# A change to a kernel

A Trainium2 kernel in raw Bass. Each change is traced through the code before it is run; then its result is given, and at the end why.

## The inputs

From the reference program:

~~~python
D_MODEL = 1024
BATCH = 1
SEQ = 128
DEPTH = 1
DEC_BATCH = 1
DEC_SEQ = 512
PAST_LEN = 128
GRID_W = 64
D_RNN = D_MODEL
RNN_HEADS = 16
RNN_BLOCK = D_RNN // RNN_HEADS
RG_CONV_W = 4
RG_C = 8.0
D_CONV = D_MODEL
CONV_K = 31
N_EXPERTS = 16
EC_CAPACITY = 2
D_FF_E = 2 * D_MODEL
D_IN = D_RNN + 2 * D_CONV + 2 * D_MODEL
EPS = 1e-6
kernel_name = 'hybrid_rglru_conformer_ecmoe_diffusion_step'
_drawn_inputs = setup_inputs
def setup_inputs(seed: int = 0) -> dict:
    key = jax.random.key(seed)
    ks = jax.random.split(key, 32)
    f32 = jnp.float32
    nrm = lambda k, shape, s: jax.random.normal(k, shape, f32) * s
    u = jax.random.uniform(ks[12], (DEPTH, 2, D_RNN), f32, minval=0.9, maxval=0.999)
    a0 = u ** (1.0 / RG_C)
    lam = jnp.log(a0) - jnp.log1p(-a0)
    return {
        'x_prompt': nrm(ks[0], (BATCH, SEQ, D_MODEL), 1.0),
        'x_sample': nrm(ks[1], (DEC_BATCH, DEC_SEQ, D_MODEL), 1.0),
        'state_rglru': nrm(ks[2], (DEC_BATCH, DEPTH, 2, D_RNN), 0.5),
        'c': nrm(ks[3], (DEC_BATCH, D_MODEL), 1.0),
        'c_ctx': nrm(ks[4], (D_MODEL,), 1.0),
        'norm1_g': 1.0 + nrm(ks[5], (DEPTH, D_MODEL), 0.02),
        'norm2_g': 1.0 + nrm(ks[6], (DEPTH, D_MODEL), 0.02),
        'w_mod': nrm(ks[7], (DEPTH, D_MODEL, 6 * D_MODEL), 0.5 * D_MODEL ** -0.5),
        'b_mod': nrm(ks[8], (DEPTH, 6 * D_MODEL), 0.01),
        'w_in': nrm(ks[9], (DEPTH, D_MODEL, D_IN), D_MODEL ** -0.5),
        'rnn_conv_w': nrm(ks[10], (DEPTH, RG_CONV_W, D_RNN), RG_CONV_W ** -0.5),
        'rnn_conv_b': nrm(ks[11], (DEPTH, D_RNN), 0.01),
        'rnn_gate_w': nrm(ks[13], (DEPTH, 2, 2, RNN_HEADS, RNN_BLOCK, RNN_BLOCK), RNN_BLOCK ** -0.5),
        'rnn_gate_b': nrm(ks[14], (DEPTH, 2, 2, D_RNN), 0.01),
        'rnn_lambda': lam,
        'w_rnn_out': nrm(ks[15], (DEPTH, D_RNN, D_MODEL), D_RNN ** -0.5),
        'conv_dw_w': nrm(ks[16], (DEPTH, CONV_K, D_CONV), CONV_K ** -0.5),
        'conv_dw_b': nrm(ks[17], (DEPTH, D_CONV), 0.01),
        'conv_ln_g': 1.0 + nrm(ks[18], (DEPTH, D_CONV), 0.02),
        'conv_ln_b': nrm(ks[19], (DEPTH, D_CONV), 0.01),
        'w_conv_out': nrm(ks[20], (DEPTH, D_CONV, D_MODEL), D_CONV ** -0.5),
        'w_out': nrm(ks[21], (DEPTH, D_MODEL, D_MODEL), D_MODEL ** -0.5),
        'w_router': nrm(ks[22], (DEPTH, D_MODEL, N_EXPERTS), D_MODEL ** -0.5),
        'w_e1': nrm(ks[23], (DEPTH, N_EXPERTS, D_MODEL, D_FF_E), D_MODEL ** -0.5),
        'w_e3': nrm(ks[24], (DEPTH, N_EXPERTS, D_MODEL, D_FF_E), D_MODEL ** -0.5),
        'w_e2': nrm(ks[25], (DEPTH, N_EXPERTS, D_FF_E, D_MODEL), D_FF_E ** -0.5),
        'final_norm_g': 1.0 + nrm(ks[26], (D_MODEL,), 0.02),
    }
def setup_inputs(seed=0):
    import zlib
    import numpy as np
    out = dict(_drawn_inputs(seed))
    spreads = {}
    factors = {'norm1_g': 5.482,
     'norm2_g': 8.0,
     'rnn_gate_b': 8.0,
     'conv_dw_b': 8.0,
     'conv_ln_g': 8.0,
     'conv_ln_b': 8.0,
     'final_norm_g': 2.781}
    for name, (base, spread) in spreads.items():
        noise = np.random.default_rng([zlib.crc32(name.encode()), seed]).standard_normal(out[name].shape)
        drawn = base * np.exp(spread * noise) if base else spread * noise
        out[name] = __import__('jax').numpy.asarray(drawn.astype(out[name].dtype))
    for name, factor in factors.items():
        out[name] = (out[name] * factor).astype(out[name].dtype)
    return out
~~~

## The kernel

This version passes the check below. Parts that the changes do not touch are left out, as marked.

~~~python
from contextlib import ExitStack
import concourse.bass as bass
from concourse import mybir
P = 128
D = 1024
KD = D // P
NP, NS = 128, 512
N = NP + NS
NT = N // P
HALF = N // 2
GRID_W = 64
GRID_H = NS // GRID_W
TAPS4 = 4
TAPS31 = 31
MID = TAPS31 // 2
E = 16
FF = 2 * D
KF = FF // P
CAP_P = 2 * NP // E
CAP_S = 2 * NS // E
CAP = CAP_S + CAP_P
# ... lines 22 to 27 stand in the diff
ALU = mybir.AluOpType
ACT = mybir.ActivationFunctionType
AX = mybir.AxisListType
F32 = mybir.dt.float32
F32R = mybir.dt.float32r
U32 = mybir.dt.uint32
C_BMOD, C_N1, C_N2, C_LNG, C_LNB, C_TAB = 0, 48, 56, 64, 72, 80
G_STATE, G_RCB, G_CDB, G_RCW, G_GB, G_LAM, G_CDW, G_NLAM = 0, 2, 3, 4, 8, 12, 14, 45
NG = 47
NCOLS = C_TAB + 8 * NG
SLOT = 4096
NSLOT = 6
# ... lines 40 to 43 left out
class Steps:
    def __init__(self, eng, sem):
        self.eng, self.sem, self.n = eng, sem, 0
    def did(self, ins):
        ins.then_inc(self.sem, 1)
        self.n += 1
    def wait(self, back=0):
        if self.n > back:
            self.eng.wait_ge(self.sem, self.n - back)
    def restart(self):
        self.wait()
# ... lines 55 to 70 left out
def trunk_layer(nc, a):
# ... lines 72 to 85 left out
    xn_dram = nc.dram_tensor("xn_dram", [N, D], F32, kind="Internal").ap()
    acc_dram = nc.dram_tensor("acc_dram", [N, D], F32, kind="Internal").ap()
    with ExitStack() as ctx:
        place = {}
        def sb(name, shape, dt=F32):
            place[name] = -(-nc.sbuf_base // 32) * 32
            return ctx.enter_context(nc.sbuf_tensor(name, shape, dt))
        def rounded(name, under, at, *shape):
            return nc.alloc_sbuf_tensor_at(name, [P, *shape], F32R, offset=place[under] + 4 * at)
        def sem(name):
            return ctx.enter_context(nc.semaphore(name))
        ring = sb("ring", [P, NSLOT * SLOT])
        uT = sb("uT", [P, KD, N])
        xr = sb("xr", [P, NT, D])
# ... lines 100 to 103 left out
        gw = sb("gw", [P, 2, 4, P])
        cols = sb("cols", [P, NCOLS])
        cur = sb("cur", [P, NG, 2])
        cur_taps = sb("cur_taps", [P, G_RCW + 1 - G_RCB, 2])
        modc = sb("modc", [P, 48, 2])
        a1 = sb("a1", [P, KD, 2])
        a2 = sb("a2", [P, KD, 2])
        ident = sb("ident", [P, P])
        ones = sb("ones", [P, P])
        vecs = sb("vecs", [P, 4, P])
        c_rows = sb("c_rows", [2 * KD, P])
        mod_tiles = sb("mod_tiles", [4 * 16, P])
        silu_c = sb("silu_c", [P, KD, 4])
        silu_parts = sb("silu_parts", [P, KD, 4], F32R)
        sp = sb("sp", [P, 5, 16])
        ln_sq = sb("ln_sq", [P, 2, N])
        last = sb("last", [P, 2, KD])
        last_t = sb("last_t", [16, P])
        wr = sb("wr", [P, KD, E])
# ... lines 123 to 132 stand in the diff
        idx_s = sb("idx_s", [CAP, 1], U32)
        ps = ctx.enter_context(nc.psum_tensor("ps", [P, 8, 512], F32))
        turned_merged = ps[:, 5:7, :].rearrange("p b c -> p (b c)")[:, 0:N]
        def flat(t):
            return t[:, :, :].rearrange("p a b -> p (a b)")
        ya_f, cu_f = flat(ya), flat(cu)
        def slot(s, n=1):
            return ring[:, s * SLOT:(s + n) * SLOT]
        def temps(at, *shape):
# ... lines 142 to 144 left out
            v = ring[:, TEMPS + at:TEMPS + at + n]
# ... lines 146 to 150 left out
        at = 0
        lr_r = temps(at, 2, 2, LX)
        lr_i = temps(at + 4 * LX, 2, 2, LX)
        lr_a = temps(at + 8 * LX, 2, 2, LX)
        lr_q = temps(at + 12 * LX, 2, 2, LX)
        at = 16 * LX
        glu = temps(at, 2, N)
# ... lines 158 to 167 stand in the diff
        u_hi = rounded("u_hi", "xr", 0, KD, N)
        u_lo = rounded("u_lo", "uT", 0, KD, N)
        m_lo = rounded("m_lo", "uT", 0, KD, N)
        a_lo = rounded("a_lo", "ring", WA_OFF, 3, KD, 256)
        a_hi = [rounded(f"a_hi{n}", "ring", c, KD, 256) for n, c in enumerate((6 * D, 22 * D))]
        ya_lo = rounded("ya_lo", "ya", 0, KD, N)
        yb_lo = rounded("yb_lo", "cu", 0, KD, N)
        xn2 = ring[:, at + 2 * NT * D:at + 3 * NT * D].rearrange("p (t d) -> p t d", t=NT)
        b_raw = ring[:, 2 * D:6 * D].rearrange("p (n k c) -> p n k c", n=4, k=2)
        b_lo = rounded("b_lo", "ring", 2 * D, 4, 2, 512)
        b_hi = [rounded(f"b_hi{n}", "ring", c, 2, 512) for n, c in enumerate((0, D, 6 * D, 7 * D))]
# ... lines 179 to 181 left out
        mod_lo = rounded("mod_lo", "ring", 0, 4, 2, 2 * D)
        mod_hi = rounded("mod_hi", "ring", 4 * SLOT, 2, 2, 2 * D)
# ... lines 184 to 190 left out
        xe = ya_f[0:CAP, D:2 * D]
# ... lines 192 to 205 left out
        wr_loaded = sem("wr_loaded")
# ... lines 207 to 238 left out
        gate_done = sem("gate_done")
# ... lines 240 to 286 left out
        x2_ready = sem("x2_ready")
        ssq2_ready = sem("ssq2_ready")
        ms2_ready = sem("ms2_ready")
        root2_ready = sem("root2_ready")
        r2_ready = sem("r2_ready")
        xn2_ready = sem("xn2_ready")
        rows_stored = sem("rows_stored")
        vt_turned = sem("vt_turned")
# ... lines 295 to 302 stand in the diff
        soft_turned = sem("soft_turned")
        top_ready = sem("top_ready")
        top_turned = sem("top_turned")
        idx_ready = sem("idx_ready")
        w_loaded = [sem(f"w_loaded{s}") for s in range(NSLOT)]
        unit_hi = sem("unit_hi")
        unit_split = sem("unit_split")
# ... lines 310 to 314 left out
        xe_loaded = sem("xe_loaded")
# ... lines 316 to 330 left out
        dve_step = sem("dve_step")
# ... lines 332 to 361 left out
        def _(eng):
# ... lines 363 to 369 left out
            def load_a(i, kind):
                eng.dma_start(wa(kind), w_in[:, :, bass.ds(i * 256 + kind * D, 256)]).then_inc(wa_loaded[kind], 16)
# ... lines 372 to 379 left out
            for t in range(NT):
                eng.dma_start(xr[:, t, :], x_prompt if t == 0 else x_sample[t - 1]).then_inc(x_loaded, 16)
            eng.dma_start(wr[:, :, :], w_router).then_inc(wr_loaded, 16)
# ... lines 383 to 389 left out
            with eng.Fori(0, 3) as i:
# ... lines 391 to 393 left out
                eng.wait_ge(gate_done, i * 8 + 8)
# ... lines 395 to 398 left out
            for q in range(36):
# ... lines 400 to 404 left out
                if q == 20:
# ... lines 406 to 413 left out
                    eng.dma_start(bias2, a["b_mod"][0:1, 5 * D:6 * D].broadcast_to([CAP, D])).then_inc(slot_rows_loaded, 16)
                for t in {32: (0,), 33: (1,), 34: (2,), 35: (3, 4)}.get(q, ()):
                    eng.dma_start(xr[:, t, :], x_prompt if t == 0 else x_sample[t - 1]).then_inc(x_reloaded, 16)
# ... lines 417 to 421 left out
            for part in range(2):
                eng.dma_start(g1b[:, part, :], mod_rows[part:part + 1, 2 * D:3 * D].broadcast_to([P, D])).then_inc(rows_loaded, 16)
            eng.dma_start(bias1, a["b_mod"][0:1, 2 * D:3 * D].broadcast_to([P, D])).then_inc(rows_loaded, 16)
# ... lines 425 to 435 left out
            eng.wait_ge(vt_turned, NT)
            eng.wait_ge(rows_stored, 16 * 2 * NT)
            load_chunk(0, 4)
            load_chunk(0, 5)
            eng.dma_start(gf, a["final_norm_g"].rearrange("(o d) -> o d", o=1).broadcast_to([P, D])).then_inc(gf_loaded, 16)
# ... lines 441 to 454 left out
            eng.wait_ge(scattered, 16 * E)
            for t in range(NT):
                eng.dma_start(xr[:, t, :], acc_dram[P * t:P * t + P, :]).then_inc(fin_loaded[t], 16)
            for t in range(NT):
                eng.wait_ge(out_ready, t + 1)
                eng.dma_start(a["y_prompt"][0] if t == 0 else a["y_sample"][0].rearrange("(t p) d -> t p d", p=P)[t - 1],
                              xr[:, t, :]).then_inc(out_stored, 16)
# ... lines 462 to 464 left out
        def _(eng):
# ... lines 466 to 468 left out
            step.wait()
# ... lines 470 to 473 left out
            eng.memset(gw[:, :, :, :], 0.0).then_inc(consts_ready, 1)
            def vec_in(rows, tile, src):
                n = src.shape[0]
                eng.dma_start(vecs[rows:rows + n, tile, :], src).then_inc(vec_loaded, 16)
# ... lines 478 to 495 left out
                eng.dma_start(mod_rows[:, i * (2 * D):(i + 1) * (2 * D)], mod_row).then_inc(mod_row_stored, 16)
            with eng.Fori(0, 4) as i:
                for n in range(4):
                    t, d = n // 2, n % 2
                    eng.wait_ge(gate_sig, i * 8 + (2 * n + 2))
                    eng.wait_ge(xc_ready, i * 2 + (t + 1))
                    eng.tensor_tensor(lr_i[:, t, d, :], lr_i[:, t, d, :], xc[:, t, :], ALU.mult).then_inc(ix_ready, 1)
# ... lines 503 to 508 stand in the diff
                eng.indirect_dma_start(out=xe, out_offset=None, in_=xn_dram,
                                       in_offset=bass.IndirectOffsetOnAxis(ap=idx_g[:, 0:1], axis=0))\
# ... lines 511 to 517 stand in the diff
                eng.wait_ge(xe_loaded, i * 16 + 16)
                gather(i + 1)
                step.did(eng.tensor_copy(idx_s[:, :], idx_t[:, bass.ds(i, 1)]))
                step.wait()
                eng.wait_ge(ye_ready, i + 1)
                eng.indirect_dma_start(out=acc_dram, out_offset=bass.IndirectOffsetOnAxis(ap=idx_s[:, 0:1], axis=0),
                                       in_=ye, in_offset=None, compute_op=ALU.add).then_inc(scattered, 16)
# ... lines 525 to 527 left out
        def _(eng):
            for at, c in ((0, a["c_ctx"]), (KD, a["c"][0])):
                eng.dma_start(c_rows[at:at + KD, :], c.rearrange("(r p) -> r p", p=P)).then_inc(c_loaded, 16)
# ... lines 531 to 534 left out
            step.wait()
            eng.activation(silu_parts[:, :, 0:2].rearrange("p k s -> p s k"), silu_c[:, :, 0:2].rearrange("p k s -> p s k"), ACT.Copy).then_inc(silu_ready, 1)
# ... lines 537 to 543 left out
            def mod_sums(i):
# ... lines 545 to 549 left out
                eng.activation(mod_row.rearrange("s (b c) -> s b c", b=4), ps[0:4, b:b + 4, :], ACT.Copy).then_inc(mod_row_ready, 1)
# ... lines 551 to 555 left out
            for t in range(NT):
                if t:
                    eng.wait_ge(ssq_ready, t)
                eng.activation(xn1[:, t, :], xr[:, t, :], ACT.Square, accum_out=rstat[:, 0, t:t + 1]).then_inc(ssq_ready, 1)
            eng.wait_ge(ms_ready, 1)
            eng.activation(rstat[:, 2, :], rstat[:, 1, :], ACT.Sqrt).then_inc(root_ready, 1)
# ... lines 562 to 564 left out
            for t in range(NT):
                eng.activation(xn1[:, t, :], xr[:, t, :], ACT.Copy, scale=rstat[:, 3, t:t + 1]).then_inc(xn1_ready, 1)
            mod_high(6)
            def ut_part(k):
                eng.wait_ge(xt_turned, k + 1)
                eng.activation(uT[:, k, 0:NP], ps[:, 2 * (k % 2) + 1, 0:NP], ACT.Identity,
                               scale=a1[:, k, 0:1], bias=modc[:, k, 0:1]).then_inc(ut_prompt, 1)
# ... lines 572 to 581 left out
            for h in range(2):
                eng.activation(u_hi[:, 4 * h:4 * h + 4, :], uT[:, 4 * h:4 * h + 4, :], ACT.Copy).then_inc(u_hi_ready, 1)
# ... lines 584 to 586 left out
            step.wait()
            eng.activation(sp[:, 1, :], sp[:, 0, :], ACT.Exp, scale=-1.0).then_inc(exp_lam_ready, 1)
# ... lines 589 to 591 left out
            def a_high(i, kind, first=False):
# ... lines 593 to 597 left out
                eng.activation(a_hi[kind % 2][:, :, :], wa(kind), ACT.Copy).then_inc(a_hi_ready, 1)
# ... lines 599 to 606 left out
            def piece_high(q):
# ... lines 608 to 612 left out
                eng.activation(b_hi[q % 4][:, :, :], b_raw[:, q % 4, :, :], ACT.Copy).then_inc(piece_hi, 1)
# ... lines 614 to 621 left out
            def first_tap(i):
                eng.wait_ge(taps_ready, i + 1)
                eng.wait_ge(xr_copied, i * 2 + 2)
                for t in range(2):
                    eng.activation(xc[:, t, :], xpad[:, t, 0:LX], ACT.Identity, scale=cur_taps[:, G_RCW - G_RCB, t:t + 1],
                                   bias=cur_taps[:, 0, t:t + 1]).then_inc(tap0_ready, 1)
            def act_channels(i, final):
# ... lines 629 to 639 left out
                for n in range(8):
# ... lines 641 to 643 left out
                    eng.wait_ge(gate_done, i * 8 + (n + 1))
                    eng.activation(dst, ps[:, b:b + 2, 0:LX // 2], ACT.Sigmoid,
                                   bias=cur[:, G_GB + 2 * d + g, t:t + 1]).then_inc(gate_sig, 1)
                eng.wait_ge(gate_sig, i * 8 + 8)
                for n in range(4):
# ... lines 649 to 651 left out
                    step.wait(1)
# ... lines 653 to 682 left out
            def yb_high(k0, k1):
                for k in range(k0, k1):
                    eng.wait_ge(ln_scaled, k + 1)
                    for out in (y_hi, cu):
                        ins = eng.activation(out[:, k, :], cu[:, k, :], ACT.Silu, scale=cols[:, C_LNG + k:C_LNG + k + 1],
                                             bias=cols[:, C_LNB + k:C_LNB + k + 1])
# ... lines 689 to 692 left out
            for h in range(2):
                eng.activation(y_hi[:, 4 * h:4 * h + 4, :], ya[:, 4 * h:4 * h + 4, :], ACT.Copy).then_inc(y_hi_ready, 1)
# ... lines 695 to 721 left out
            def merged_high(k):
                eng.wait_ge(mt_turned, k + 1)
                eng.activation(m_hi[:, k, :], turned_merged, ACT.Copy).then_inc(mt_hi_ready, 1)
            for k in range(4):
                merged_high(k)
                piece_high(32 + k)
            merged_high(4)
            piece_high(36)
            merged_high(5)
            merged_high(6)
            piece_high(37)
# ... lines 733 to 767 stand in the diff
                    if free is not None:
                        eng.wait_ge(unit_used, units(*free, half))
                    eng.activation(w_hi[m % 2][:, 2 * half:2 * half + 2, :], chunk(m)[:, 2 * half:2 * half + 2, :],
                                   ACT.Copy).then_inc(unit_hi, 1)
            def hi_xe(n):
                eng.wait_ge(xe_modulated, n)
                eng.activation(xe_hi[:, :, :], xeT[:, :, :], ACT.Copy).then_inc(xe_hi_ready, 1)
# ... lines 775 to 778 left out
            def hi_h(i, half):
                eng.wait_ge(h_turned, i * 2 + (half + 1))
                eng.activation(h_hi[:, 8 * half:8 * half + 8, :].rearrange("p (b k) c -> p b (k c)", b=2),
                               ps[:, 6:8, 0:4 * CAP], ACT.Copy).then_inc(h_hi_ready, 1)
# ... lines 783 to 797 left out
            eng.wait_ge(rows_stored, 16 * 2 * NT)
# ... lines 799 to 805 left out
            for t in range(NT + 1):
                if t < NT:
# ... lines 808 to 810 left out
                    eng.activation(xn1[:, t % 2, :], xr[:, t, :], ACT.Square, accum_out=rstat[:, 0, t:t + 1]).then_inc(fin_ssq, 1)
                if t:
                    eng.wait_ge(fin_ms, t)
                    eng.activation(rstat[:, 2, t - 1:t], rstat[:, 1, t - 1:t], ACT.Sqrt).then_inc(fin_root, 1)
        @block.vector
        def _(eng):
            step = Steps(eng, dve_step)
            def inverse_root(ssq_sem, n, ms_sem, root_sem, t0, t1):
                eng.wait_ge(ssq_sem, n)
                eng.tensor_scalar(rstat[:, 1, t0:t1], rstat[:, 0, t0:t1], 1.0 / D, EPS, ALU.mult, ALU.add).then_inc(ms_sem, 1)
            def mod_low(n):
                for half in range(2):
                    eng.wait_ge(mod_hi_ready, n + half + 1)
                    eng.tensor_tensor(mod_lo[:, n % 4, half, :], slot(n % 4)[:, 2 * D * half:2 * D * half + 2 * D],
                                      mod_hi[:, n // 2 % 2, half, :].bitcast(F32), ALU.subtract).then_inc(mod_split, 1)
            def mod_columns(i):
# ... lines 827 to 830 left out
                step.wait()
# ... lines 832 to 842 left out
            eng.tensor_tensor(silu_parts[:, :, 2:4].rearrange("p k s -> p s k"), silu_c[:, :, 0:2].rearrange("p k s -> p s k"),
                              silu_parts[:, :, 0:2].bitcast(F32).rearrange("p k s -> p s k"), ALU.subtract).then_inc(silu_split, 1)
# ... lines 845 to 850 left out
            eng.reciprocal(rstat[:, 3, :], rstat[:, 2, :]).then_inc(r_ready, 1)
# ... lines 852 to 864 left out
            for h in range(2):
                eng.wait_ge(u_hi_ready, h + 1)
                eng.tensor_tensor(u_lo[:, 4 * h:4 * h + 4, :], uT[:, 4 * h:4 * h + 4, :], u_hi[:, 4 * h:4 * h + 4, :].bitcast(F32),
                                  ALU.subtract).then_inc(u_split, 1)
# ... lines 869 to 873 left out
            step.wait()
            step.did(eng.reciprocal(poly, s2))
            step.wait()
# ... lines 877 to 917 left out
            def dve_channels(i, final):
# ... lines 919 to 959 left out
                for n in range(4):
                    t, d = n // 2, n % 2
                    eng.wait_ge(decay_sq, i * 4 + (n + 1))
                    eng.scalar_tensor_tensor(out=lr_q[:, t, d, :], in0=lr_q[:, t, d, :], scalar=1.0, in1=lr_r[:, t, d, :],
                                             op0=ALU.add, op1=ALU.mult).then_inc(in_sq, 1)
# ... lines 965 to 971 left out
                step.wait()
# ... lines 973 to 981 left out
                step.wait()
# ... lines 983 to 988 left out
                eng.tensor_copy(last[:, 1, bass.ds(i * 2, 2)], lr_r[:, :, 1, 0]).then_inc(lru_done, 1)
# ... lines 990 to 996 left out
            def centre(k0, k1):
                for k in range(k0, k1):
                    eng.tensor_tensor(cu[:, k, :], cu[:, k, :], ln_mu, ALU.add).then_inc(ln_centred, 1)
            def yb_low(k0, k1):
                for k in range(k0, k1):
                    eng.wait_ge(yb_hi_ready, k + 1)
                    eng.tensor_tensor(yb_lo[:, k, :], cu[:, k, :], y_hi[:, k, :].bitcast(F32), ALU.subtract).then_inc(yb_split, 1)
            def merge_tiles(g):
                order = MERGES.index(g)
                rows = gate_rows2 if g == 3 else gate_rows
                for t in range(NT):
# ... lines 1008 to 1011 left out
                    if g < 4:
                        eng.tensor_tensor(m, rows[t], ps[:, tile_bank(n), :], ALU.mult).then_inc(m_ready, 1)
                    else:
                        step.did(eng.tensor_tensor(rows[t], rows[t], ps[:, tile_bank(n), :], ALU.mult))
                        step.wait()
                        eng.tensor_tensor(m, m, rows[t], ALU.add).then_inc(m_ready, 1)
            piece_low(7)
            for h in range(2):
                eng.wait_ge(y_hi_ready, h + 1)
                eng.tensor_tensor(ya_lo[:, 4 * h:4 * h + 4, :], ya[:, 4 * h:4 * h + 4, :], y_hi[:, 4 * h:4 * h + 4, :].bitcast(F32),
                                  ALU.subtract).then_inc(y_split, 1)
# ... lines 1023 to 1028 left out
            step.wait()
# ... lines 1030 to 1043 left out
            for g in range(3, 7):
# ... lines 1045 to 1047 left out
                if g == 3:
                    step.wait()
                    for k in range(KD):
                        eng.tensor_tensor(cu[:, k, :], cu[:, k, :], ln_rs, ALU.mult).then_inc(ln_scaled, 1)
# ... lines 1052 to 1058 left out
            def merged_low(k):
                eng.wait_ge(mt_hi_ready, k + 1)
                eng.tensor_tensor(m_lo[:, k, :], turned_merged, m_hi[:, k, :].bitcast(F32), ALU.subtract).then_inc(mt_split, 1)
            for k in range(4):
# ... lines 1063 to 1065 left out
                piece_low(32 + k)
                if k == 0:
                    eng.wait_ge(slot_rows_loaded, 16 * 7)
                    step.did(eng.tensor_tensor(g2b, g2b, g2b_lo, ALU.add))
                    step.wait()
                    eng.tensor_tensor(g2b, g2b, bias2, ALU.add).then_inc(rows_ready, 1)
                    for table, column in ((xe_scale, a2), (xe_shift, modc[:, 24:24 + KD, :])):
# ... lines 1073 to 1078 stand in the diff
            merged_low(6)
            piece_low(37)
            merged_low(7)
            eng.wait_ge(rows_loaded, 16 * 3)
            step.did(eng.tensor_tensor(g1b, g1b, g1b_lo, ALU.add))
            step.wait()
            for s in range(2):
                step.did(eng.tensor_tensor(g1b[:, s, :], g1b[:, s, :], bias1, ALU.add))
            piece_low(38)
            def residual(h, t):
                n = NT * (8 + h) + t
                eng.wait_ge(tile_done, n + 1)
                b = 5 + t % 2 if h else tile_bank(n)
                x = xr[:, t, 512 * h:512 * h + 512]
# ... lines 1093 to 1158 stand in the diff
                step.did(eng.tensor_tensor(xeT.rearrange("p (b k) c -> p b (k c)", b=2), ps[:, 0:2, 0:half * CAP],
                                           xe_scale.rearrange("p (b k) c -> p b (k c)", b=2), ALU.mult))
                step.wait()
                eng.tensor_tensor(xeT[:, :, :], xeT[:, :, :], xe_shift, ALU.add).then_inc(xe_modulated, 1)
            def split_piece(i, m):
                for half in range(2):
                    w = chunk(m)[:, 2 * half:2 * half + 2, :]
                    eng.wait_ge(unit_hi, units(i, m, half))
                    eng.tensor_tensor(w_lo(m)[:, 2 * half:2 * half + 2, :], w,
                                      w_hi[m % 2][:, 2 * half:2 * half + 2, :].bitcast(F32), ALU.subtract)\
                        .then_inc(unit_split, 1)
            def split_xe(n):
                eng.wait_ge(xe_hi_ready, n)
                eng.tensor_tensor(xe_lo[:, :, :], xeT[:, :, :], xe_hi[:, :, :].bitcast(F32), ALU.subtract).then_inc(xeT_ready, 1)
            def hidden(i, half):
# ... lines 1174 to 1176 left out
                eng.tensor_tensor(v, v, ps[0:CAP, 2:4, :], ALU.mult).then_inc(h_ready, 1)
            def split_h(i, half):
                eng.wait_ge(h_hi_ready, i * 2 + (half + 1))
                hi, lo = (x[:, 8 * half:8 * half + 8, :].rearrange("p (b k) c -> p b (k c)", b=2) for x in (h_hi, h_lo))
                eng.tensor_tensor(lo, ps[:, 6:8, 0:4 * CAP], hi.bitcast(F32), ALU.subtract).then_inc(hT_ready, 1)
# ... lines 1182 to 1215 left out
            for t in range(NT + 1):
                if t < NT:
                    inverse_root(fin_ssq, t + 1, fin_ms, fin_root, t, t + 1)
                if t:
# ... lines 1220 to 1222 left out
                    step.wait()
                    eng.scalar_tensor_tensor(out=xr[:, n, :], in0=xr[:, n, :], scalar=rstat[:, 3, n:t], in1=gf,
                                             op0=ALU.mult, op1=ALU.mult).then_inc(out_ready, 1)
        @block.tensor
        def _(eng):
            eng.wait_ge(consts_ready, 4)
            eng.wait_ge(c_loaded, 32)
            eng.transpose(ps[:, 7, 0:2 * KD], c_rows[:, :], ident[0:2 * KD, 0:2 * KD]).then_inc(c_turned, 1)
# ... lines 1231 to 1245 left out
            def mod_turn(i):
                eng.wait_ge(mod_tiled, 16 * i + 16)
                eng.transpose(ps[:, 4 * (i % 2), 0:64], mod_tiles[:, :], ident[0:64, 0:64]).then_inc(mod_turned, 1)
# ... lines 1249 to 1261 left out
            first = C_TAB + 8 * G_RCW
# ... lines 1263 to 1285 left out
            with eng.Fori(0, 4) as i:
# ... lines 1287 to 1301 left out
                for n in range(8):
# ... lines 1303 to 1313 left out
                    ins.then_inc(gate_done, 1)
# ... lines 1315 to 1348 left out
            eng.transpose(ps[0:16, 7, 0:P], flat(last), ident[:, :]).then_inc(last_turned, 1)
# ... lines 1350 to 1376 left out
            for k in range(KD):
# ... lines 1378 to 1383 left out
                    parts = ((m_hi, b_hi[k // 2][:, k % 2, :]), (m_hi, b_lo[:, k // 2, k % 2, :]), (m_lo, b_hi[k // 2][:, k % 2, :]))
                    for n, (x, w) in enumerate(parts):
                        ins = eng.matmul(ps[:, tile_bank(NT * 8 + t), :], x[:, k, P * t:P * t + P], w,
                                         start=k == 0 and n == 0, stop=k == KD - 1 and n == 2)
                    if k == KD - 1:
                        ins.then_inc(tile_done, 1)
                if k in (1, 3, 5):
# ... lines 1391 to 1396 stand in the diff
                for k in range(KD):
                    if t == 0 and k % 2 == 0:
                        eng.wait_ge(piece_split, 37 + k // 2)
                    for n, (x, w) in enumerate(((m_hi, b_hi[k // 2][:, k % 2, :]), (m_hi, b_lo[:, k // 2, k % 2, :]),
# ... lines 1401 to 1450 stand in the diff
                    ins = eng.transpose(ps[:, k // 4, CAP * (k % 4):CAP * (k % 4) + CAP], xe[:, P * k:P * k + P],
                                        ident[0:CAP, 0:CAP])
                ins.then_inc(xe_turned, 1)
            def turn_h(half):
                for k in range(8):
                    ins = eng.transpose(ps[:, 6 + k // 4, CAP * (k % 4):CAP * (k % 4) + CAP],
                                        hs[:, (8 * half + k) * P:(8 * half + k + 1) * P], ident[0:CAP, 0:CAP])
                ins.then_inc(h_turned, 1)
            eng.wait_ge(idx_ready, 3)
            turn_xe(1)
            with eng.Fori(0, E) as i:
                eng.wait_ge(xeT_ready, i + 1)
                def rows_times(m, bank, x_hi, x_lo, k0, first, last_one):
# ... lines 1464 to 1513 left out
~~~

## The check

Each version is built for the chip and then run in the instruction-level simulator with its race detector on. The run must end, and the outputs must be finite and agree with the reference within bounds. A version can fail by a data race, a semaphore race, a deadlock, NaN or inf, wrong values, a read of memory that it has not written, or a refusal by the build. The simulator fills memory that was never written with NaN and refuses most reads of bytes that still belong to an earlier tile.

## Change 1, to the kernel above

~~~diff
--- before.py
+++ after.py
@@ -22,6 +22,7 @@
 DIN = 5 * D
 EPS = 1e-6
 RG_C = 8.0
+R_LATE, R_PROMPT = 32, 64
 S0 = NP + 3
 LX = 644
 LXP = LX + TAPS4
@@ -123,10 +124,14 @@
         rstat = sb("rstat", [P, 4, NT])
         soft = sb("soft", [P, NT, E])
         sstat = sb("sstat", [P, 3, NT])
-        lg = sb("lg", [E, N])
-        idx = sb("idx", [E, CAP], U32)
-        idx_f = sb("idx_f", [E, CAP])
-        gates_e = sb("gates_e", [E, CAP])
+        wrs = sb("wrs", [P, KD, 2, E])
+        logit_shift = sb("logit_shift", [P, 2, E])
+        lg = sb("lg", [R_PROMPT + E, NS // 2])
+        best = sb("best", [R_PROMPT + E, CAP_S])
+        idx = sb("idx", [R_PROMPT + E, CAP_S], U32)
+        idx_off = sb("idx_off", [96, 1])
+        pick = sb("pick", [CAP_S, 2, E])
+        idx_f = sb("idx_f", [CAP_S, E])
         idx_t = sb("idx_t", [CAP, E + 1], U32)
         gate_t = sb("gate_t", [CAP, E])
         idx_g = sb("idx_g", [CAP, 1], U32)
@@ -158,10 +163,13 @@
         cv = temps(at + 2 * N, 2, N)
         xc = temps(at + 4 * N, 2, LX)
         ln_mu = gw[:, :, :, :].rearrange("p a b c -> p (a b c)")[:, 0:N]
+        gw_rest = gw[:, :, :, :].rearrange("p a b c -> p (a b c)")[:, N:2 * 4 * P]
+        soft_groups = gw_rest[:, 0:192].rearrange("p (h g e) -> p h g e", h=2, g=3)
+        packed = gw_rest[0:R_PROMPT + E, 192:192 + 2 * CAP].rearrange("p (a c) -> p a c", a=2)
         ln_rs = ring[:, 2 * SLOT:2 * SLOT + N]
         at = 2 * SLOT + D
         merged = ring[:, at:at + NT * D].rearrange("p (t d) -> p t d", t=NT)
-        vT = ring[:, at:at + N * KD].rearrange("p (k c) -> p k c", k=KD)
+        x2T = ring[:, at:at + N * KD].rearrange("p (k c) -> p k c", k=KD)
         gate_rows2 = [ring[:, at + NT * D + 512 * t:at + NT * D + 512 * (t + 1)] for t in range(NT)]
         m_hi = rounded("m_hi", "ring", at + NT * D, KD, N)
         y_hi = rounded("y_hi", "ring", at + 2 * NT * D, KD, N)
@@ -295,8 +303,12 @@
         vt_dve = sem("vt_dve")
         vt_act = sem("vt_act")
         logit_done = sem("logit_done")
-        lg_ready = sem("lg_ready")
-        lg_turned = sem("lg_turned")
+        wrs_ready = sem("wrs_ready")
+        shift_done = sem("shift_done")
+        shift_ready = sem("shift_ready")
+        groups_cleared = sem("groups_cleared")
+        best_ready = sem("best_ready")
+        best_packed = sem("best_packed")
         max_ready = sem("max_ready")
         exp_ready = sem("exp_ready")
         soft_ready = sem("soft_ready")
@@ -503,6 +515,18 @@
                 for t in range(2):
                     eng.wait_ge(conv_done, i * 2 + (t + 1))
                     eng.tensor_copy(cu[:, bass.ds(i * 2 + t, 1), :], cv[:, t:t + 1, :]).then_inc(cv_copied, 1)
+            eng.wait_ge(gate_done, 4 * 8)
+            eng.memset(packed, 0.0).then_inc(groups_cleared, 1)
+            eng.wait_ge(groups_cleared, 1)
+            eng.memset(idx_off[0:R_LATE, :], float(NP)).then_inc(groups_cleared, 1)
+            eng.wait_ge(groups_cleared, 2)
+            eng.memset(idx_off[R_LATE:R_PROMPT, :], float(NP + NS // 2)).then_inc(groups_cleared, 1)
+            eng.wait_ge(groups_cleared, 3)
+            eng.memset(idx_off[R_PROMPT:96, :], 0.0).then_inc(groups_cleared, 1)
+            eng.wait_ge(groups_cleared, 4)
+            eng.memset(soft_groups[:, :, 0:2, :], 0.0).then_inc(groups_cleared, 1)
+            eng.wait_ge(groups_cleared, 5)
+            eng.memset(soft_groups[:, :, 2, :], -1.0).then_inc(groups_cleared, 1)
             def gather(col):
                 step.did(eng.tensor_copy(idx_g[:, :], idx_t[:, bass.ds(col, 1)]))
                 step.wait()
@@ -511,7 +535,8 @@
                     .then_inc(xe_loaded, 16)
             eng.wait_ge(idx_ready, 3)
             eng.wait_ge(rows_stored, 16 * 2 * NT)
-            gather(0)
+            eng.indirect_dma_start(out=xe, out_offset=None, in_=xn_dram,
+                                   in_offset=bass.IndirectOffsetOnAxis(ap=idx_t[:, 0:1], axis=0)).then_inc(xe_loaded, 16)
             step.restart()
             with eng.Fori(0, E) as i:
                 eng.wait_ge(xe_turned, i + 1)
@@ -733,35 +758,44 @@
             merged_high(7)
             piece_high(38)
             piece_high(39)
-            def norm_rows(t):
+            def norm_root(t):
                 eng.wait_ge(x2_ready, NT + t + 1)
-                if t:
-                    eng.wait_ge(xn2_ready, t)
                 eng.activation(xn2[:, t, :], xr[:, t, :], ACT.Square, accum_out=rstat[:, 0, t:t + 1]).then_inc(ssq2_ready, 1)
+                if t == NT - 1:
+                    copy_half(t)
                 eng.wait_ge(ms2_ready, t + 1)
                 eng.activation(rstat[:, 2, t:t + 1], rstat[:, 1, t:t + 1], ACT.Sqrt).then_inc(root2_ready, 1)
+            def norm_rows(t):
                 eng.wait_ge(r2_ready, t + 1)
                 eng.activation(xn2[:, t, :], xr[:, t, :], ACT.Copy, scale=rstat[:, 3, t:t + 1]).then_inc(xn2_ready, 1)
+                eng.dma_start(acc_dram[P * t:P * t + P, :], xr[:, t, :]).then_inc(rows_stored, 16)
                 eng.wait_ge(xn2_ready, t + 1)
                 eng.dma_start(xn_dram[P * t:P * t + P, :], xn2[:, t, :]).then_inc(rows_stored, 16)
-                eng.dma_start(acc_dram[P * t:P * t + P, :], xr[:, t, :]).then_inc(rows_stored, 16)
-            def modulate_half(t):
+            def copy_half(t):
                 eng.wait_ge(vt_turned, t + 1)
-                for k in range(4, KD):
-                    ins = eng.activation(vT[:, k, P * t:P * t + P], ps[:, 2 * (t % 2) + 1, P * (k - 4):P * (k - 3)], ACT.Identity,
-                                         scale=a2[:, k, min(t, 1):min(t, 1) + 1], bias=modc[:, 24 + k, min(t, 1):min(t, 1) + 1])
-                ins.then_inc(vt_act, 1)
-            for t in range(NT - 1):
+                eng.activation(x2T[:, 4:KD, P * t:P * t + P], ps[:, 2 * (t % 2) + 1, :].rearrange("p (k c) -> p k c", k=4),
+                               ACT.Copy).then_inc(vt_act, 1)
+            for t in range(2):
+                norm_root(t)
                 norm_rows(t)
-                if t:
-                    modulate_half(t - 1)
-            modulate_half(NT - 2)
-            norm_rows(NT - 1)
-            modulate_half(NT - 1)
-            for t in range(NT):
-                eng.wait_ge(max_ready, 1)
-                eng.activation(soft[:, t, :], ps[:, 5, 16 * t:16 * t + 16], ACT.Exp, bias=sstat[:, 0, t:t + 1],
-                               accum_out=sstat[:, 1, t:t + 1]).then_inc(exp_ready, 1)
+            copy_half(0)
+            copy_half(1)
+            norm_root(2)
+            norm_rows(2)
+            copy_half(2)
+            norm_root(3)
+            norm_rows(3)
+            copy_half(3)
+            norm_root(4)
+            eng.wait_ge(max_ready, 1)
+            eng.activation(soft[:, :, :], soft[:, :, :], ACT.Exp).then_inc(exp_ready, 1)
+            norm_rows(4)
+            eng.wait_ge(groups_cleared, 6)
+            eng.wait_ge(best_ready, 1)
+            eng.activation(packed[0:E, 1, 0:CAP_S], best[0:E, :], ACT.Copy).then_inc(best_packed, 1)
+            eng.activation(packed[R_LATE:R_LATE + E, 1, 0:CAP_S][:, ::-1], best[R_LATE:R_LATE + E, :], ACT.Copy).then_inc(best_packed, 1)
+            eng.activation(packed[R_PROMPT:R_PROMPT + E, 1, CAP_S:CAP], best[R_PROMPT:R_PROMPT + E, 0:CAP_P], ACT.Copy)\
+                .then_inc(best_packed, 1)
             def hi_piece(i, m, free):
                 eng.wait_ge(w_loaded[MOE_SLOTS[m % NSLOT]], i * 32 + 16 * (m // NSLOT + 1))
                 for half in range(2):
@@ -1073,6 +1107,10 @@
                         for s, lo, hi in ((1, 0, CAP_S), (0, CAP_S, CAP)):
                             ins = eng.tensor_copy(table[:, :, lo:hi], column[:, :, s:s + 1].broadcast_to([P, KD, hi - lo]))
                     ins.then_inc(xe_tables, 1)
+                    eng.wait_ge(wr_loaded, 16)
+                    for s in range(2):
+                        eng.tensor_tensor(wrs[:, :, s, :], wr[:, :, :], a2[:, :, s:s + 1].broadcast_to([P, KD, E]), ALU.mult)\
+                            .then_inc(wrs_ready, 1)
             merged_low(4)
             piece_low(36)
             merged_low(5)
@@ -1093,66 +1131,110 @@
                 step.did(eng.tensor_tensor(prod[:, n % 2, :], ps[:, b, :], g1b[:, min(t, 1), 512 * h:512 * h + 512], ALU.mult))
                 step.wait()
                 eng.tensor_tensor(x, x, prod[:, n % 2, :], ALU.add).then_inc(x2_ready, 1)
-            def modulate_half(t):
+            def copy_half(t):
                 eng.wait_ge(vt_turned, t + 1)
-                for k in range(4):
-                    ins = eng.tensor_scalar(vT[:, k, P * t:P * t + P], ps[:, 2 * (t % 2), P * k:P * k + P],
-                                            a2[:, k, min(t, 1):min(t, 1) + 1], modc[:, 24 + k, min(t, 1):min(t, 1) + 1],
-                                            ALU.mult, ALU.add)
-                ins.then_inc(vt_dve, 1)
+                eng.tensor_copy(x2T[:, 0:4, P * t:P * t + P], ps[:, 2 * (t % 2), :].rearrange("p (k c) -> p k c", k=4))\
+                    .then_inc(vt_dve, 1)
+            def mean_square(t):
+                inverse_root(ssq2_ready, t + 1, ms2_ready, root2_ready, t, t + 1)
+            def row_scale(t):
+                eng.wait_ge(root2_ready, t + 1)
+                eng.reciprocal(rstat[:, 3, t:t + 1], rstat[:, 2, t:t + 1]).then_inc(r2_ready, 1)
             def logits(t):
                 eng.wait_ge(logit_done, t + 1)
-                eng.tensor_copy(lg[:, P * t:P * t + P], ps[0:E, 4, P * (t % 4):P * (t % 4) + P]).then_inc(lg_ready, 1)
+                eng.wait_ge(r2_ready, t + 1)
+                step.did(eng.scalar_tensor_tensor(out=soft[:, t, :], in0=ps[:, 4, E * t:E * t + E], scalar=rstat[:, 3, t:t + 1],
+                                                  in1=logit_shift[:, min(t, 1), :], op0=ALU.mult, op1=ALU.add))
             eng.wait_ge(x_reloaded, 16 * NT)
             step.wait()
             for t in range(NT):
                 if t == 3:
                     piece_low(39)
                 residual(0, t)
-            for t in range(NT):
+            eng.wait_ge(shift_done, 1)
+            eng.tensor_copy(logit_shift.rearrange("p s e -> p (s e)"), ps[:, 3, 0:2 * E]).then_inc(shift_ready, 1)
+            for t in range(2):
                 residual(1, t)
-                inverse_root(ssq2_ready, t + 1, ms2_ready, root2_ready, t, t + 1)
-                eng.wait_ge(root2_ready, t + 1)
-                eng.reciprocal(rstat[:, 3, t:t + 1], rstat[:, 2, t:t + 1]).then_inc(r2_ready, 1)
-                if t:
-                    modulate_half(t - 1)
-                if t >= 2:
-                    logits(t - 2)
-            modulate_half(NT - 1)
-            logits(NT - 2)
-            logits(NT - 1)
-            eng.wait_ge(lg_turned, 1)
-            step.did(eng.tensor_reduce(sstat[:, 2, :], ps[:, 5, 0:16 * NT].rearrange("p (t e) -> p t e", e=E), AX.X, ALU.max))
-            step.wait()
-            eng.tensor_scalar(sstat[:, 0, :], sstat[:, 2, :], -1.0, None, ALU.mult).then_inc(max_ready, 1)
-            eng.wait_ge(exp_ready, NT)
+                mean_square(t)
+                row_scale(t)
+            eng.wait_ge(shift_ready, 1)
+            copy_half(0)
+            copy_half(1)
+            residual(1, 2)
+            mean_square(2)
+            row_scale(2)
+            logits(0)
+            logits(1)
+            copy_half(2)
+            residual(1, 3)
+            mean_square(3)
+            row_scale(3)
+            logits(2)
+            copy_half(3)
+            residual(1, 4)
+            logits(3)
+            copy_half(4)
+            mean_square(4)
+            row_scale(4)
+            logits(4)
+            step.wait()
+            step.did(eng.tensor_reduce(sstat[:, 0, :], soft[:, :, :], AX.X, ALU.max))
+            step.wait()
+            eng.tensor_tensor(soft[:, :, :], soft[:, :, :], sstat[:, 0, :].rearrange("p (t o) -> p t o", o=1).broadcast_to([P, NT, E]),
+                              ALU.subtract).then_inc(max_ready, 1)
+            eng.wait_ge(exp_ready, 1)
+            step.did(eng.tensor_reduce(sstat[:, 1, :], soft[:, :, :], AX.X, ALU.add))
+            step.wait()
             step.did(eng.reciprocal(sstat[:, 2, :], sstat[:, 1, :]))
             step.wait()
-            for t in range(NT):
-                eng.tensor_scalar(soft[:, t, :], soft[:, t, :], sstat[:, 2, t:t + 1], None, ALU.mult).then_inc(soft_ready, 1)
-            eng.wait_ge(soft_turned, NT)
-            step.did(eng.tensor_copy(lg[:, 0:NP], ps[0:E, 6, 0:NP]))
-            step.did(eng.tensor_copy(lg[:, NP:N], ps[0:E, 7, :]))
-            step.wait()
-            for rows, first, rounds in ((lg[:, NP:N], 0, CAP_S // 8), (lg[:, 0:NP], CAP_S, CAP_P // 8)):
-                for r in range(rounds):
-                    best = gates_e[:, first + 8 * r:first + 8 * r + 8]
-                    step.did(eng.max(best, rows))
+            eng.wait_ge(groups_cleared, 6)
+            scale = sstat[:, 2, :].rearrange("p (t o) -> p t o", o=1).broadcast_to([P, NT, E])
+            for g in range(2):
+                eng.tensor_tensor(soft_groups[:, :, g, 0:E], soft[:, 1 + 2 * g:3 + 2 * g, :], scale[:, 1 + 2 * g:3 + 2 * g, :], ALU.mult)\
+                    .then_inc(soft_ready, 1)
+            eng.tensor_tensor(soft_groups[:, 0, 2, 0:E], soft[:, 0, :], scale[:, 0, :], ALU.mult).then_inc(soft_ready, 1)
+            eng.wait_ge(soft_turned, 1)
+            step.did(eng.tensor_copy(lg[:, :], ps[0:R_PROMPT + E, 6, 0:NS // 2]))
+            step.wait()
+            for r in range(CAP_S // 8):
+                eight = best[:, 8 * r:8 * r + 8]
+                ins = eng.max(eight, lg[:, :])
+                if r < CAP_S // 8 - 1:
+                    step.did(ins)
                     step.wait()
-                    step.did(eng.max_index(idx[:, first + 8 * r:first + 8 * r + 8], best, rows))
-                    if r < rounds - 1:
-                        step.wait()
-                        step.did(eng.match_replace(rows, best, rows, -1.0))
-                        step.wait()
-            step.wait()
-            step.did(eng.tensor_scalar(idx_f[:, 0:CAP_S], idx[:, 0:CAP_S], float(NP), None, ALU.add))
-            eng.tensor_copy(idx_f[:, CAP_S:CAP], idx[:, CAP_S:CAP]).then_inc(top_ready, 1)
+                else:
+                    ins.then_inc(best_ready, 1)
+                    eng.wait_ge(best_ready, 1)
+                step.did(eng.max_index(idx[:, 8 * r:8 * r + 8], eight, lg[:, :]))
+                if r < CAP_S // 8 - 1:
+                    step.wait()
+                    step.did(eng.match_replace(lg[:, :], eight, lg[:, :], -1.0))
+                    step.wait()
+            step.wait()
+            for first, last_row, out, n in ((0, E, packed[0:E, 0, 0:CAP_S], CAP_S),
+                                            (R_LATE, R_LATE + E, packed[R_LATE:R_LATE + E, 0, 0:CAP_S][:, ::-1], CAP_S),
+                                            (R_PROMPT, R_PROMPT + E, packed[R_PROMPT:R_PROMPT + E, 0, CAP_S:CAP], CAP_P)):
+                eng.tensor_scalar(out, idx[first:last_row, 0:n], idx_off[first:last_row, :], None, ALU.add).then_inc(top_ready, 1)
             eng.wait_ge(top_turned, 1)
-            eng.tensor_copy(idx_t[:, 0:E], ps[0:CAP, 0, 0:E]).then_inc(idx_ready, 1)
-            eng.tensor_copy(idx_t[:, E:E + 1], ps[0:CAP, 0, E - 1:E]).then_inc(idx_ready, 1)
-            eng.tensor_copy(gate_t[:, :], ps[0:CAP, 0, E:2 * E]).then_inc(idx_ready, 1)
+            i_early, i_late = (ps[0:CAP_S, 0, c:c + E] for c in (0, R_LATE))
+            v_early, v_late = (ps[0:CAP_S, 0, CAP + c:CAP + c + E] for c in (0, R_LATE))
+            step.did(eng.tensor_copy(idx_t[CAP_S:CAP, 0:E], ps[CAP_S:CAP, 0, R_PROMPT:R_PROMPT + E]))
+            step.did(eng.tensor_copy(pick[:, 1, :], i_late))
+            step.did(eng.tensor_copy(gate_t[0:CAP_S, :], v_late))
+            step.wait()
+            step.did(eng.tensor_tensor(pick[:, 0, :], v_early, gate_t[0:CAP_S, :], ALU.is_ge))
+            step.did(eng.tensor_tensor(idx_f[:, :], i_early, pick[:, 1, :], ALU.subtract))
+            step.wait()
+            step.did(eng.tensor_tensor(idx_f[:, :], idx_f[:, :], pick[:, 0, :], ALU.mult))
+            step.wait()
+            eng.tensor_tensor(idx_t[0:CAP_S, 0:E], idx_f[:, :], pick[:, 1, :], ALU.add).then_inc(idx_ready, 1)
+            eng.wait_ge(idx_ready, 1)
+            step.did(eng.tensor_tensor(gate_t[0:CAP_S, :], v_early, gate_t[0:CAP_S, :], ALU.max))
+            eng.tensor_copy(gate_t[CAP_S:CAP, :], ps[CAP_S:CAP, 0, CAP + R_PROMPT:CAP + R_PROMPT + E]).then_inc(idx_ready, 1)
+            eng.tensor_copy(idx_t[:, E:E + 1], idx_t[:, E - 1:E]).then_inc(idx_ready, 1)
             eng.wait_ge(idx_ready, 3)
             eng.wait_ge(rows_ready, 1)
+            step.wait()
             def modulate_xe(n):
                 eng.wait_ge(xe_turned, n)
                 half = KD // 2
@@ -1391,6 +1473,17 @@
                     ins.then_inc(piece_used, 1)
                 if 1 <= k <= 4:
                     turn_merged(k + 3)
+            def turn_rows(t):
+                eng.wait_ge(x2_ready, NT + t + 1)
+                if t == 1:
+                    eng.wait_ge(shift_ready, 1)
+                if t >= 2:
+                    eng.wait_ge(vt_dve, t - 1)
+                    eng.wait_ge(vt_act, t - 1)
+                for k in range(KD):
+                    ins = eng.transpose(ps[:, 2 * (t % 2) + k // 4, P * (k % 4):P * (k % 4) + P], xr[:, t, P * k:P * k + P],
+                                        ident[:, :])
+                ins.then_inc(vt_turned, 1)
             def last_products(t):
                 if t >= 2:
                     eng.wait_ge(x2_ready, NT + t - 1)
@@ -1401,50 +1494,45 @@
                                                 (m_lo, b_hi[k // 2][:, k % 2, :]))):
                         ins = eng.matmul(ps[:, 5 + t % 2, :], x[:, k, P * t:P * t + P], w,
                                          start=k == 0 and n == 0, stop=k == KD - 1 and n == 2)
+                    if t >= 2 and k == 3:
+                        turn_rows(t - 1)
                 ins.then_inc(tile_done, 1)
-            def turn_normed(t):
-                eng.wait_ge(xn2_ready, t + 1)
-                if t >= 2:
-                    eng.wait_ge(vt_dve, t - 1)
-                    eng.wait_ge(vt_act, t - 1)
-                for k in range(KD):
-                    ins = eng.transpose(ps[:, 2 * (t % 2) + k // 4, P * (k % 4):P * (k % 4) + P], xn2[:, t, P * k:P * k + P],
-                                        ident[:, :])
-                ins.then_inc(vt_turned, 1)
             def router(t):
                 eng.wait_ge(vt_dve, t + 1)
                 eng.wait_ge(vt_act, t + 1)
-                if t >= 1:
-                    eng.wait_ge(lg_ready, t)
                 for k in range(KD):
-                    ins = eng.matmul(ps[0:E, 4, P * (t % 4):P * (t % 4) + P], wr[:, k, :], vT[:, k, P * t:P * t + P],
+                    ins = eng.matmul(ps[:, 4, E * t:E * t + E], x2T[:, k, P * t:P * t + P], wrs[:, k, min(t, 1), :],
                                      start=k == 0, stop=k == KD - 1)
                 ins.then_inc(logit_done, 1)
             eng.wait_ge(wr_loaded, 16)
-            for t in range(NT):
-                last_products(t)
-                if t == 2:
-                    eng.wait_ge(x2_ready, NT)
-                if t >= 2:
-                    turn_normed(t - 2)
-                if t >= 3:
-                    router(t - 3)
-            turn_normed(3)
+            eng.wait_ge(wrs_ready, 2)
+            for s in range(2):
+                for k in range(KD):
+                    ins = eng.matmul(ps[:, 3, E * s:E * s + E], modc[:, 24 + k, s:s + 1].broadcast_to([P, P]), wr[:, k, :],
+                                     start=k == 0, stop=k == KD - 1)
+            ins.then_inc(shift_done, 1)
+            last_products(0)
+            last_products(1)
+            eng.wait_ge(x2_ready, NT)
+            turn_rows(0)
+            last_products(2)
+            router(0)
+            last_products(3)
+            router(1)
+            last_products(4)
             router(2)
-            turn_normed(4)
             router(3)
+            turn_rows(4)
             router(4)
-            for t in range(NT):
-                eng.wait_ge(lg_ready, t + 1)
-                ins = eng.transpose(ps[:, 5, 16 * t:16 * t + 16], lg[:, P * t:P * t + P], ident[0:E, 0:E])
-            ins.then_inc(lg_turned, 1)
-            for t in range(NT):
-                eng.wait_ge(soft_ready, t + 1)
-                b, c = (6, 0) if t == 0 else (7, P * (t - 1))
-                eng.transpose(ps[0:E, b, c:c + P], soft[:, t, :], ident[:, :]).then_inc(soft_turned, 1)
-            eng.wait_ge(top_ready, 1)
-            eng.transpose(ps[0:CAP, 0, 0:E], idx_f[:, :], ident[0:E, 0:E])
-            eng.transpose(ps[0:CAP, 0, E:2 * E], gates_e[:, :], ident[0:E, 0:E]).then_inc(top_turned, 1)
+            eng.wait_ge(soft_ready, 3)
+            for h in range(2):
+                ins = eng.transpose(ps[0:R_PROMPT + E, 6, P * h:P * h + P],
+                                    soft_groups[:, h, :, :].rearrange("p g e -> p (g e)")[:, 0:R_PROMPT + E], ident[:, :])
+            ins.then_inc(soft_turned, 1)
+            eng.wait_ge(top_ready, 3)
+            eng.transpose(ps[0:CAP, 0, 0:CAP], packed[:, 0, :], ident[0:CAP, 0:CAP])
+            eng.wait_ge(best_packed, 3)
+            eng.transpose(ps[0:CAP, 0, CAP:2 * CAP], packed[:, 1, :], ident[0:CAP, 0:CAP]).then_inc(top_turned, 1)
             def turn_xe(n):
                 eng.wait_ge(xe_loaded, n * 16)
                 for k in range(KD):
~~~

### Trace

1. Hunks in order.
 - Constants `R_LATE, R_PROMPT = 32, 64`.
 - SBUF: `wrs`, `logit_shift`, `best`, `idx_off`, `pick` added; `lg`, `idx`, `idx_f` reshaped; `gates_e` gone.
 - Ring and `gw` views: `gw_rest`, `soft_groups`, `packed`; `vT` becomes `x2T`.
 - Semaphores: `lg_ready`, `lg_turned` out; `wrs_ready`, `shift_done`, `shift_ready`, `groups_cleared`, `best_ready`, `best_packed` in.
 - GpSimd: six memsets; the first gather reads `idx_t` directly.
 - ScalarE: `norm_root`, `norm_rows`, `copy_half`, one Exp, three packs.
 - VectorE: `wrs` products; `logits` scales out of bank 4; top-k over 80 rows and a merge of two lists.
 - TensorE: `turn_rows` takes raw `xr`; shift matmuls in bank 3; `router` writes bank 4 columns 16t; softmax transposes in bank 6, packed ones in bank 0.

2. Shapes. CAP_S = 64, CAP_P = 16, CAP = 80 = R_PROMPT + E. `gw` has 1024 floats per partition; after N = 640, 384 remain; 192 + 160 = 352 fit. `packed` is [80, 2, 80], so `ident[0:CAP, 0:CAP]` fits. Starts 0, 32 and 64 are quadrant starts. `ln_mu` occupies columns 0 to 639 and does not overlap.

3. Is `gw` free at the GpSimd memsets? `eng.wait_ge(gate_done, 4 * 8)` follows the last of four trips of eight gate increments. The gate matmuls have then read the last weights, so the memsets come after. `groups_cleared` chains 1 to 6, and ScalarE and VectorE wait for 6 before using these areas. `idx_off` is used by VectorE after that wait. Closed.

4. Top-k algebra. `soft_groups` flattened to 80 columns puts early samples at rows 0–15, late ones at 32–47, prompt at 64–79. The h = 1 prompt half stays -1.0, so 16 picks from 128 positive values are safe. Padding rows hold zeros, which are written. With the late list reversed, max of early[j] and late[63-j] gives the top 64 of two descending lists. Offsets are 128, 384 and 0. After transposition, columns 0, 32 and 64 and partitions 64–79 match the reads. The values are right.

5. Router algebra. The logit is r * (x2 · (a2 * wr)) + shift · wr. `scalar_tensor_tensor` does r * ps + `logit_shift`. The shift matmul's broadcast stationary operand repeats the result on all 128 partitions. `wrs` is written at k == 0 after `wr_loaded` and awaited by `wrs_ready` 2. The two softmax reductions and the subtraction use one PSUM-free tile. Correct.

6. Could the new order deadlock? PE: last 0, last 1, turn 0, last 2 (turn 1 inside at k = 3), router 0, last 3 (turn 2), router 1, last 4 (turn 3), router 2, router 3, turn 4, router 4. `turn_rows(2)` needs `x2_ready` 8, from residual(1,2), which needs only last 2; it also needs `vt_dve` 1 and `vt_act` 1, from copies of turn 0. `copy_half(1)` on DVE needs turn 1, inside last 2, which waits `x2_ready` 7 from residual(1,1), earlier on DVE. Router 4 needs copies of turn 4; ScalarE reaches `copy_half(4)` before its `ms2_ready` wait, and DVE reaches its own before `mean_square(4)`. No cycle.

7. DMA and ring. `load_chunk(0, 4)` overwrites columns 16384 onward, holding part of `m_hi` and `xn2`. `vt_turned` 5 follows last_products(4) on PE, and the matmuls finish in program order; `rows_stored` 160 covers the `xn2` stores. The first chunk loads before it are on lines left out. The first gather reads `idx_t` after `idx_ready` 3. Closed on what is printed.

8. Bank 4. `router(t)` formerly held `if t >= 1: eng.wait_ge(lg_ready, t)`, so PE did not write bank 4 before DVE had read the previous tile. That wait is removed. What orders `router(t+1)` after `logits(t)` now?
 - t = 3: router 4 waits `vt_dve` 5, from `copy_half(4)`, which DVE issues after `logits(3)`. Ordered.
 - t = 2: router 3 waits `vt_dve` 4, from `copy_half(3)`, after `logits(2)`. Ordered.
 - t = 1: router 2 waits `vt_dve` 3, from `copy_half(2)`, after `logits(1)`. Ordered.
 - t = 0: router 1 waits `vt_dve` 2 and `vt_act` 2, from `copy_half(1)`. On DVE that stands before `residual(1, 2)`, `mean_square(2)`, `row_scale(2)` and only then `logits(0)`.

9. Does something between order router 1 after `logits(0)`? PE's last_products(3) waits `x2_ready` 7, and its `turn_rows(2)` waits `x2_ready` 8, `vt_dve` 1 and `vt_act` 1. The latest of these on DVE is residual(1,2), before `logits(0)`. In the other direction `logits(0)` waits `logit_done` 1, router 0 only. So DVE's read of `ps[:, 4, 0:16]` and PE's write of `ps[:, 4, 16:32]` have no order either way.

10. Columns are disjoint, yet the bank and all four quadrants are shared. The Trainium skill (PSUM) states that TensorE write against VectorE read on one bank × quadrant collides even at disjoint columns. In time they are close: after residual(1,2), DVE waits for a Square, a Sqrt and a reciprocal, while PE runs twelve matmuls and eight transposes. Left open on every schedule.

11. Bank 3. The shift matmuls write `ps[:, 3, 0:2 * E]` after only `wr_loaded` and `wrs_ready` 2, both early. `eng.wait_ge(x2_ready, NT)` comes later, after last_products(1). The five tiles of residual(0, ·) lie in `tile_bank(40..44)`, whose definition is left out. Turned merged rows take banks 5 and 6 during that k loop, so the five come from {0, 1, 2, 3, 4, 7}; only one choice of five avoids bank 3. If bank 3 is among them, PE overwrites a tile that DVE has not read. Likely a second race, not certain.

12. Remaining PSUM. Turn 1 to banks 2 and 3 waits `shift_ready`, closing the shift read. Bank 6 softmax transposes follow `soft_ready` 3, after residual(1,3)'s read. Bank 0 packed transposes follow `top_ready`, after all copies; VectorE reads after `top_turned`. Safe.

13. Ranking. The forecast is a data race: the certain unordered pair is router 1 in bank 4 against `logits(0)`; the shift matmul in bank 3, slightly earlier, is the likely other. Both are the same class. A pass would need the detector to judge PSUM by bytes alone and `tile_bank` to avoid bank 3.

Verdict before the run: it fails with a data race (chance of passing: 24 in 100).

### Result

The version failed with a data race.

~~~text
PsumBankConflict: PSUM bank conflict (core 0): PE WRITE(ps) and the earlier DVE READ(ps) both use PSUM bank 4, partitions 0-31, and nothing orders them: the earlier instruction is DVE instruction #711 and engine PE is only synchronized with DVE instructions through #708.
Prior Instruction I-2411 : DVE TensorScalarPtr wait:S[r2_ready]>=1 out=[dt.float32@soft_set:[[80, 128], [1, 16]]] in=[dt.float32@ps_set+2048:[[4096, 128], [1, 16]], dt.float32@rstat_set+15:[[20, 128], [1, 1]], dt.float32@logit_shift_set:[[32, 128], [1, 16]]] op0=AluOpType.mult reverse0=False op1=AluOpType.add reverse1=False apply_transpose=False is_tensor_scalar_addr=False is_scalar_tensor_tensor=True is_tensor_tensor_scan=False negate_second_output=False  update:S[dve_step]++1
Current Instruction I-4809 :  PE Matmult wait:S[vt_act]>=2 out=[dt.float32@ps_set+2064:[[4096, 128], [1, 16]]] in=[dt.float32@wrs_set+16:[[256, 128], [1, 16]], dt.float32@ring_set+9344:[[24576, 128], [1, 128]]] start_tensor_calc=True stop_tensor_calc=False tile_size=(128, 128) tile_position=(0, 0) 
~~~

## Trying a fix

Steps 8 and 9 found it. The prior read, I-2411 (DVE #711, bank 4 at `ps_set+2048`), is `logits(0)`; the current write, I-4809 (`ps_set+2064`, waiting for `vt_act` 2), is `router(1)`. The order has to reach #711; `logits(0)` ahead of `copy_half(1)` makes `vt_dve` 2 supply it.

~~~diff
--- before.py
+++ after.py
@@ -1160,9 +1160,9 @@
             eng.wait_ge(shift_ready, 1)
             copy_half(0)
+            logits(0)
             copy_half(1)
             residual(1, 2)
             mean_square(2)
             row_scale(2)
-            logits(0)
             logits(1)
             copy_half(2)
~~~

`router(1)` already waits for `vt_dve` 2, now raised after `logits(0)`; the later routers were ordered. The move closes no cycle: `logits(0)` needs `router(0)`, which needs last_products(2), `x2_ready` 7 and the copies of tile 0, all earlier. No semaphore or space is added. The risk is a later fault hidden so far; bank 3 looks unlikely, since the run passed the shift matmuls without a report. Chance of passing: 84 in 100.

The patched version passed the check.

The run confirms that no conflict shows once `logits(0)` stands before `copy_half(1)`; the patched version was not run on a chip. It cures the fault and leaves the rest of the change in place. It gives up an overlap: VectorE's `copy_half(1)` and `residual(1, 2)` can no longer run before `router(0)` has finished. `router` still has no wait that names the read of bank 4, so the order rests on where each `logits` call stands before the VectorE `copy_half` call that raises `vt_dve`.

## Why change 1 failed

PSUM is guarded by bank and 32-partition quadrant, which the Trainium skill's PSUM page gives as the rule. The columns of two tiles in bank 4 may differ without making a write beside a read safe. In the passing kernel `eng.wait_ge(lg_ready, t)` in `router` protected the bank, and the change dropped it.

A run on a chip could go wrong: the same page says a TensorE write and a VectorE read of one bank and quadrant raise `PSUM_COLLISION` when they overlap in time, and the read can return wrong data (not run).

The trace in hindsight. The forecast was right, by the right cause. Steps 8 and 9 decided it, and step 10 applied the rule by bank and quadrant.

Step 11 is false in "Likely a second race", and step 13 repeats it as "the likely other". The shift matmuls into `ps[:, 3, 0:2 * E]` keep the same waits in the patched version, which ran without a conflict. That estimate rested on `tile_bank`, which is left out. Step 7's "overwrites columns 16384 onward" rested on left-out lines too, `load_chunk` and `MOE_SLOTS`; no run contradicts it.

To carry over. When a change drops a wait between a PSUM reader and the next matmul, list for each tile what orders that read before the next write into the same bank and quadrant. Disjoint columns do not help.
